# A change to a kernel

A Trainium2 kernel in Tile. Each change is traced through the code before it is run; then its result is given, and at the end why.

## The inputs

From the reference program:

~~~python
D_MODEL = 1024
BATCH = 1
SEQ = 256
DEPTH = 1
MIX_WIDTH = D_MODEL
SGU_GROUPS = 4
SGU_CH = D_MODEL // 8
SGU_WIDTH = SGU_GROUPS * SGU_CH
CHUNK = 128
DIFF_HEADS = 4
DIFF_QK_DIM = D_MODEL // 16
DIFF_V_DIM = 2 * DIFF_QK_DIM
DIFF_QK_WIDTH = DIFF_HEADS * 2 * DIFF_QK_DIM
DIFF_WIDTH = DIFF_HEADS * DIFF_V_DIM
Q_BLOCK = 128
IN_WIDTH = 2 * SGU_WIDTH + 2 * DIFF_QK_WIDTH + DIFF_WIDTH
MEM_LEN = 256
MEM_HEADS = 4
MEM_HEAD_DIM = D_MODEL // MEM_HEADS
MEM_WIDTH = MEM_HEADS * MEM_HEAD_DIM
N_GROUPS = 4
EXPERTS_PER_GROUP = 8
N_EXPERTS = N_GROUPS * EXPERTS_PER_GROUP
TOP_K = 2
D_EXPERT = D_MODEL // 2
EXPERT_BLOCK = 128
RMS_EPS = 1e-6
LN_EPS = 1e-5
DEPTH_2 = 2
N_A_LAYERS = (DEPTH_2 + 1) // 2
N_B_LAYERS = DEPTH_2 - N_A_LAYERS
HEAD_DIM = 64
MEM_WIDTH_2 = MEM_HEADS * HEAD_DIM
PRIMARY_WIDTH = D_MODEL - MEM_WIDTH_2
B_HEADS = PRIMARY_WIDTH // HEAD_DIM
CONV_CH = PRIMARY_WIDTH
CONV_WIDTH = 31
D_FF = 256 * ((8 * D_MODEL // 3 + 255) // 256)
MOBA_BLOCK = 256
def setup_inputs(seed=0):
    out = dict(first_inputs(seed))
    for name, value in second_inputs(seed + 1).items():
        if name != "x":
            out[name + "_2"] = value
    return out
def setup_inputs(seed=0):
    import zlib
    import numpy as np
    out = dict(_drawn_inputs(seed))
    spreads = {}
    factors = {'sgu_ln_b': 4.055,
     'lambda_k1': 4.47,
     'lambda_q2': 4.519,
     'norm_xq': 2.751,
     'norm_mem': 3.775,
     'b_router_group': 18.62,
     'b_router_expert': 7.278,
     'ffn1_norm_g_2': 8.0,
     'mix_norm_g_2': 8.0,
     'mem_norm_g_2': 8.0,
     'mem_q_norm_g_2': 8.0,
     'mem_k_norm_g_2': 8.0,
     'ffn2_norm_g_2': 8.0,
     'a_dw_bias_2': 33.752,
     'a_ln_g_2': 64.0,
     'a_ln_b_2': 64.0,
     'kv_norm_g_2': 36.081,
     'k_norm_g_2': 33.023,
     'b_q_norm_g_2': 40.185}
    for name, (base, spread) in spreads.items():
        noise = np.random.default_rng([zlib.crc32(name.encode()), seed]).standard_normal(out[name].shape)
        drawn = base * np.exp(spread * noise) if base else spread * noise
        out[name] = __import__('jax').numpy.asarray(drawn.astype(out[name].dtype))
    for name, factor in factors.items():
        out[name] = (out[name] * factor).astype(out[name].dtype)
    return out
~~~

## The kernel

This version passes the check below. Parts that the changes do not touch are left out, as marked.

~~~python
import math
from contextlib import ExitStack
import concourse.bass as bass
import concourse.tile as tile
from concourse import mybir
from concourse._compat import with_exitstack
from concourse.masks import make_identity
F32 = mybir.dt.float32
F32R = mybir.dt.float32r
I32 = mybir.dt.int32
AF = mybir.ActivationFunctionType
ALU = mybir.AluOpType
AX = mybir.AxisListType
PSUM = bass.MemoryType.PSUM
P = 128
D = 1024
S = 256
NEG = -1.0e30
PIECES = 4
HALF = "half"
_MAGIC = 1.5 * 2.0**23
_FREQ = [1.0 / 500000.0 ** (i / 8.0) for i in range(8)]
def _parts(x, n, bits):
    out = []
    for _ in range(n):
        m, e = math.frexp(x)
        v = math.ldexp(round(math.ldexp(m, bits)), e - bits)
        out.append(v)
        x -= v
    return out
_TURN = _parts(1.0 / (2.0 * math.pi), 4, 11)
_ROWS = [
# ... lines 33 to 37 left out
class K:
    def __init__(self, ctx, tc, a, out):
        self.tc, self.nc, self.a, self.out = tc, tc.nc, a, out
        nc = self.nc
        E = ctx.enter_context
        self.const = E(tc.tile_pool(name="const", bufs=1))
        self.small = E(tc.tile_pool(name="small", bufs=4))
        self.xs = E(tc.tile_pool(name="xs", bufs=4))
        self.rings = [(E(tc.tile_pool(name="ring", bufs=3)), 3)]
        self.ps = E(tc.tile_pool(name="ps", bufs=4, space=PSUM))
        self.ring2 = E(ExitStack())
        self.sp = None
        self.n = self.turn = 0
        self.ident = self.const.tile([P, P], F32, name="ident")
        make_identity(nc, self.ident)
        self.ones = self.const.tile([P, P], F32, name="ones")
        nc.gpsimd.memset(self.ones, 1.0)
        self.mhalf = self.const.tile([P, 16], F32, name="mhalf")
        nc.gpsimd.memset(self.mhalf, -0.5)
        self.X = self.const.tile([P, 2, D], F32, name="X")
    def name(self, s):
        self.n += 1
        return f"{s}_{self.n}"
    def mm(self, out, l, r, start, stop):
        self.nc.tensor.matmul(out, l, r, start=start, stop=stop, skip_group_check=True)
    def bank(self, tag="mm"):
        return self.ps.tile([P, 512], F32, tag=tag, name=self.name(tag), bufs=4)
    def rsqrt(self, out, in_, scale, eps, w):
        nc = self.nc
        t = self.small.tile([P, 16], F32, tag="rsq", name=self.name("rsq"))
        nc.vector.tensor_scalar(t[: in_.shape[0], :w], in_, scale, eps, op0=ALU.mult, op1=ALU.add)
        nc.gpsimd.tensor_tensor(out=out, in0=t[: in_.shape[0], :w], in1=self.mhalf[: in_.shape[0], :w], op=ALU.pow)
    def first_rows(self):
        nc, a = self.nc, self.a
        g0 = self.const.tile([16, P], F32, name="g0")
        for i, nm in enumerate(("norm_mix", "norm_mem")):
            nc.sync.dma_start(g0[8 * i : 8 * i + 8, :], a[nm].rearrange("a (r p) -> (a r) p", p=P))
        self.G0 = self.const.tile([P, 16], F32, name="G0")
        t = self.bank()
        nc.tensor.transpose(t[:, :16], g0, self.ident[:16, :16])
        nc.vector.tensor_copy(self.G0, t[:, :16])
    def rows_to_partitions(self):
        nc, a = self.nc, self.a
        g1 = self.const.tile([P, P], F32, name="g1")
        g2 = self.const.tile([32, P], F32, name="g2")
        nc.gpsimd.memset(g1, 0.0)
        nc.gpsimd.memset(g2, 0.0)
        for tile_, rows in ((g1, _ROWS), (g2, _ROWS2)):
            for nm, r, n in rows:
                src = a[nm]
                if len(src.shape) == 2:
                    src = src.rearrange("a d -> (a d)")
                nc.scalar.dma_start(tile_[r : r + n, :], src.rearrange("(r p) -> r p", p=P))
        rows = [a[nm][l : l + 1, :] for l in range(2) for nm in ("mem_q_norm_g_2", "mem_k_norm_g_2")]
        rows += [a["k_norm_g_2"].rearrange("(o d) -> o d", o=1), a["b_q_norm_g_2"]]
        for i, r in enumerate(rows):
            for h in range(2):
                nc.scalar.dma_start(g2[18 + i : 19 + i, h * 64 : h * 64 + 64], r)
        self.G = self.const.tile([P, P], F32, name="G")
        self.G2 = self.const.tile([P, 32], F32, name="G2")
# ... lines 98 to 101 left out
        nc.vector.tensor_copy(self.G2, t[:, P : P + 32])
        self.grow = {nm: r for nm, r, _ in _ROWS}
    def load(self, src, pieces=1):
        n = src.shape[1]
        v = self.raw().rearrange("p (a b) -> p a b", a=n)
        for i in range(pieces):
            c = slice(i * n // pieces, (i + 1) * n // pieces)
            self.nc.sync.dma_start(v[:, c], src[:, c])
        return v
    def raw(self):
        order = [r for r, n in self.rings for _ in range(n)]
        self.turn += 1
        return order[self.turn % len(order)].tile([P, 2048], F32, tag="raw", name=self.name("raw"))
    def split(self, v):
        nc = self.nc
        k, n = v.shape[1], v.shape[2]
        hi = self.sp.tile([P, 2048], F32R, tag="hi", name=self.name("hi"))
        lo = self.sp.tile([P, 2048], F32R, tag="lo", name=self.name("lo"))
        v = v.rearrange("p a b -> p (a b)")
        for i in range(PIECES):
            c = slice(i * 2048 // PIECES, (i + 1) * 2048 // PIECES)
            nc.scalar.activation(hi[:, c], v[:, c], AF.Copy)
            nc.vector.tensor_tensor(out=lo[:, c], in0=v[:, c], in1=hi.bitcast(F32)[:, c], op=ALU.subtract)
        return hi.rearrange("p (a b) -> p a b", a=k), lo.rearrange("p (a b) -> p a b", a=k)
    def wcols(self, w, c0, n=256, pieces=1):
        self.wcols_last = self.split(self.load(w[:, c0 : c0 + n].rearrange("(k p) n -> p k n", p=P), pieces))
        return self.wcols_last
    def wrows(self, w, r0, c0=0, n=1024):
        kk = 2048 // n
        return self.split(self.load(w[r0 : r0 + kk * P, c0 : c0 + n].rearrange("(k p) n -> p k n", p=P)))
    def xpair(self):
        return tuple(self.xs.tile([P, 8, S], F32R, tag="x", name=self.name("x")) for _ in range(2))
    def hilo(self, hi, lo, src, scale=None):
        nc = self.nc
        if scale is None:
            h = nc.scalar.activation(hi, src, AF.Copy)
            l = nc.vector.tensor_tensor(out=lo, in0=src, in1=hi.bitcast(F32), op=ALU.subtract)
        else:
            h = nc.scalar.activation(hi, src, AF.Copy, scale=scale)
            l = nc.vector.scalar_tensor_tensor(out=lo, in0=src, scalar=scale, in1=hi.bitcast(F32), op0=ALU.mult, op1=ALU.subtract)
        return h.ins, l.ins
    def xT(self, X, outs, part=range(4)):
        nc = self.nc
        for k2 in part:
            b = self.bank()
            for kk in range(2):
                for t in range(2):
                    k = 2 * k2 + kk
                    nc.tensor.transpose(b[:, kk * S + t * P : kk * S + (t + 1) * P], X[:, t, k * P : (k + 1) * P], self.ident)
            for kk in range(2):
                k = 2 * k2 + kk
                for (h, l), g in outs:
                    self.behind = self.hilo(h[:, k, :], l[:, k, :], b[:, kk * S : (kk + 1) * S], g[:, k : k + 1])
    def gain(self, nm, l=0):
        r = self.grow[nm] + 8 * l
        return self.G[:, r : r + 8]
    def stats(self, X, behind=None):
        nc = self.nc
        if behind is not None:
            with self.tc.issue_after(behind[0]):
                return self.stats(X)
        ss = self.small.tile([P, 2], F32, tag="ss", name=self.name("ss"))
        rs = self.small.tile([P, 2], F32, tag="rs", name=self.name("rs"))
        for t in range(2):
            junk = self.small.tile([P, D], F32, tag="junk", name=self.name("junk"), bufs=1)
            nc.scalar.activation(junk, X[:, t, :], AF.Square, accum_out=ss[:, t : t + 1])
        self.rsqrt(rs, ss, 1.0 / D, 1e-6, 2)
        return rs
    def tokens_to_rows(self, rs):
        nc = self.nc
        b = self.bank()
        for t in range(2):
            dg = self.small.tile([P, P], F32, tag="diag", name=self.name("diag"), bufs=2)
            nc.vector.tensor_scalar(dg, self.ident, rs[:, t : t + 1], None, op0=ALU.mult)
            self.mm(b[:, t * P : (t + 1) * P], self.ones, dg, True, True)
        o = self.small.tile([P, S], F32, tag="rsb", name=self.name("rsb"), bufs=2)
        nc.scalar.activation(o, b[:, :S], AF.Copy)
        return o
    def proj_T(self, bank, w, x, js=(0, 1), k_outer=False, more=None):
        (wh, wl), (xh, xl) = w, x
        ks = range(8)
        order = [(k, j) for k in ks for j in js] if k_outer else [(k, j) for j in js for k in ks]
        for n, (k, j) in enumerate(order):
            if n == 4 and more is not None:
                more()
            o = bank[:, j * S : (j + 1) * S]
            c = slice(j * P, (j + 1) * P)
            self.mm(o, wh[:, k, c], xh[:, k, :], k == 0 and (j == 0 or not k_outer), False)
            self.mm(o, wh[:, k, c], xl[:, k, :], False, False)
            self.mm(o, wl[:, k, c], xh[:, k, :], False, k == 7)
    def wtok(self, w, c0):
        return [self.wrows(w, 512 * kk, c0, 512) for kk in range(2)]
    def tok512(self, w, c0, x, tag="mm", pre=None, more=None):
        banks = [[self.bank(tag)] for _ in range(2)]
        for kk in range(2):
            if kk and more is not None:
                more()
            self.proj_tok(banks, pre[kk] if pre else self.wrows(w, 512 * kk, c0, 512), x, 4 * kk, 4, kk == 0, kk == 1)
        return [b[0] for b in banks]
    def proj_tok(self, banks, w, x, k0, nk, first, last, width=512, halves=None, ts=(0, 1)):
        (wh, wl), (xh, xl) = w, x
        for hf in range(len(banks[0])) if halves is None else halves:
            c = slice(hf * width, (hf + 1) * width)
            for t in ts:
                ts_ = slice(t * P, (t + 1) * P)
                o = banks[t][hf][:, :width]
                for k in range(nk):
                    self.mm(o, xh[:, k0 + k, ts_], wh[:, k, c], first and k == 0, False)
                    self.mm(o, xh[:, k0 + k, ts_], wl[:, k, c], False, False)
                    self.mm(o, xl[:, k0 + k, ts_], wh[:, k, c], False, last and k == nk - 1)
    def add_ring(self, name, n, side=None):
        pool = self.ring2.enter_context(self.tc.tile_pool(name=name, bufs=n, side=side, reuse_waits="tile"))
        self.rings.append((pool, n))
    def out_proj(self, w, x, order=(0, 1, 2, 3), ahead=None):
        nc = self.nc
        banks = [[self.bank("acc") for _ in range(2)] for _ in range(2)]
# ... lines 218 to 222 left out
        if ahead is not None:
            ahead()
        def add(hf):
            for t in range(2):
                o = self.X[:, t, hf * 512 : (hf + 1) * 512]
                nc.vector.tensor_tensor(out=o, in0=banks[t][hf], in1=o, op=ALU.add)
        yield from self.last(banks, wt, x, 2 * order[3], 2, add)
    def last(self, banks, w, x, k0, nk, add):
        self.proj_tok(banks, w, x, k0, nk, False, True, halves=(0,))
        add(0)
        self.proj_tok(banks, w, x, k0, nk, False, True, halves=(1,), ts=(0,))
        yield HALF
        self.proj_tok(banks, w, x, k0, nk, False, True, halves=(1,), ts=(1,))
        add(1)
    def turn_over(self, gen, outs):
        for v in gen:
            if v is HALF:
                self.xT(self.X, outs, range(2))
        return lambda: self.xT(self.X, outs, range(2, 4))
def softmax_rows(k, src, n, scale, pool, tag, sum_out=None):
    nc = k.nc
    mx = k.small.tile([P, 4], F32, tag="smx", name=k.name("smx"))
    nc.vector.tensor_reduce(out=mx[:, 0:1], in_=src, axis=AX.X, op=ALU.max)
    if isinstance(scale, float):
        nc.vector.tensor_scalar(mx[:, 1:2], mx[:, 0:1], -scale, None, op0=ALU.mult)
    else:
        nc.vector.tensor_scalar(mx[:, 1:2], mx[:, 0:1], scale, -1.0, op0=ALU.mult, op1=ALU.mult)
    e = pool.tile([P, S], F32, tag=tag, name=k.name(tag))
    nc.scalar.activation(e[:, :n], src, AF.Exp, bias=mx[:, 1:2], scale=scale, accum_out=mx[:, 2:3])
    nc.vector.reciprocal(mx[:, 3:4], mx[:, 2:3])
    return e, mx[:, 3:4]
def step(*gens):
    for g in gens:
        next(g, None)
def drain(*gens):
    for g in gens:
        for _ in g:
            pass
class First:
    def __init__(self, k, ctx):
        self.k = k
        E, tc = ctx.enter_context, k.tc
        k.sp = E(tc.tile_pool(name="split1", bufs=2))
        self.wb = E(tc.tile_pool(name="mixb", bufs=1))
        self.w2 = E(tc.tile_pool(name="mix2", bufs=2))
        k.rings.append((E(tc.tile_pool(name="ring1", bufs=1)), 1))
    def tmp(self, nm, *shape):
        return self.w2.tile([P, *shape], F32, tag="w2k", name=self.k.name(nm), bufs=4)
    def constants(self, w1):
        k, nc, a = self.k, self.k.nc, self.k.a
        bias = w1.tile([P, 4, S], F32, name="alibi")
# ... lines 274 to 280 left out
        self.lng = w1.tile([P, 512], F32, name="lng")
        self.lnb = w1.tile([P, 512], F32, name="lnb")
        self.sgb = w1.tile([P, 4, P], F32, name="sgb")
# ... lines 284 to 286 left out
        self.sw = w1.tile([P, 4, P], F32, name="sw")
# ... lines 288 to 290 left out
        self.lq = w1.tile([1, 4, 64], F32, name="lq")
        for i, nm in enumerate(("lambda_q1", "lambda_k1", "lambda_q2", "lambda_k2")):
            nc.scalar.dma_start(self.lq[:, i, :], a[nm])
        k.rows_to_partitions()
    def lam(self, w1):
        k, nc, lq = self.k, self.k.nc, self.lq
        lm = w1.tile([1, 8], F32, name="lm")
        lp = w1.tile([1, 2, 64], F32, name="lp")
# ... lines 299 to 306 left out
        self.nlam = w1.tile([P, 1], F32, name="nlam")
        nc.vector.tensor_copy(self.nlam, b[:, 0:1])
    def head(self, h):
        k, nc, w2 = self.k, self.k.nc, self.w2
# ... lines 311 to 316 left out
        s = w2.tile([P, 2, 3 * P], F32, tag="ds", name=k.name("ds"))
        st = k.small.tile([P, 4, 2, 2], F32, tag="dst", name=k.name("dst"))
# ... lines 319 to 336 left out
        pT = w2.tile([P, 3, P], F32, tag="pT", name=k.name("pT"))
# ... lines 338 to 344 left out
        o = w2.tile([P, 2, P], F32, tag="do", name=k.name("do"))
# ... lines 346 to 355 left out
    def memory(self, m, mrs):
# ... lines 357 to 359 left out
        self.mkT = self.wb.tile([P, 8, S], F32, name="mkT")
        self.mv = self.wb.tile([P, 2, D], F32, name="mv")
# ... lines 362 to 370 left out
        for hf in range(2):
# ... lines 372 to 405 left out
    def run(self, sec):
        k, nc, a, tc = self.k, self.k.nc, self.k.a, self.k.tc
        X, w2 = k.X, self.w2
        w_in = a["w_in"][0]
        pool = tc.tile_pool(name="mixa", bufs=1, side="right")
        w1 = pool.__enter__()
        x = k.xpair()
        k.xT(X, [(x, k.G0[:, 0:8])])
        uT = w1.tile([P, 4, S], F32, name="uT")
        banks = [k.bank() for _ in range(2)]
        k.proj_T(banks[0], k.wcols(w_in, 0, pieces=4), x, k_outer=True)
        rs = k.stats(X)
        k.proj_T(banks[1], k.wcols(w_in, 256), x, (0,))
        rsb = k.tokens_to_rows(rs)
        rsb2 = rsb[:, None, :].broadcast_to([P, 2, S])
        self.rs8 = k.small.tile([P, 2], F32, tag="rs8", name="rs8")
# ... lines 422 to 429 left out
        vn = w1.tile([P, 2, 512], F32, name="vn")
        for t in range(2):
            v, sq = self.tmp("gv", 4, P), self.tmp("gsq", 4, P)
            st = k.small.tile([P, 16], F32, tag="gst", name=k.name("gst"))
# ... lines 434 to 445 left out
        M = k.load(a["mem"][0].rearrange("(t p) d -> p t d", p=P))
        self.qT = w1.tile([P, 4, S], F32, name="qT")
        self.kT = w1.tile([P, 4, S], F32, name="kT")
# ... lines 449 to 459 left out
        self.val = w1.tile([P, 2, 512], F32, name="val")
# ... lines 461 to 467 left out
        at = {2 * h + d: [] for h in range(4) for d in (0, 2, 3, 5)}
        for h in range(4):
            for d in (0, 2, 3, 5):
                at.setdefault(2 * h + d, []).append(heads[h])
        for i in range(12):
            step(*at.get(i, []))
            step(mem)
            if i == 1:
                wt = k.bank()
                swT = w1.tile([P, 4, P], F32, name="swT")
# ... lines 478 to 480 left out
            if i in (3, 5):
                g2 = (i - 3) // 2
                b = k.bank()
                for gg in range(2):
                    for t in range(2):
                        g = 2 * g2 + gg
                        k.mm(b[:, gg * S + t * P : gg * S + (t + 1) * P], vn[:, t, g * P : (g + 1) * P], swT[:, g, :], True, True)
                sg = self.tmp("sg", 2, 2, P)
                nc.vector.tensor_tensor(out=sg, in0=b.rearrange("p (g t c) -> p g t c", g=2, t=2),
# ... lines 490 to 494 left out
        drain(k.out_proj(a["w_out"][0], cat))
        pool.__exit__(None, None, None)
        k.add_ring("ring2", 4, "right")
        other = sec.mem_kv(0, w2)
# ... lines 499 to 503 left out
        def query(h):
            b = k.bank()
            k.proj_T(b, k.wcols(a["w_q_mem"][0], 256 * h), x, k_outer=h == 0)
            q = self.tmp("mq", 2, S)
            nc.scalar.activation(q, b.rearrange("p (a b) -> p a b", a=2), AF.Copy)
            heads.append(self.mem_head(h, q, rs16, "acc" if h < 2 else "mm"))
        rs = k.stats(X)
        rs16 = k.small.tile([P, 2], F32, tag="rs16", name="rs16")
# ... lines 512 to 526 left out
        step(out, heads[3])
        drain(out)
C = 64
class Moe:
    def __init__(self, k):
        self.k = k
    def route(self, w1, other):
        k, nc, a = self.k, self.k.nc, self.k.a
        X = k.X
        rev = w1.tile([P, 36], F32, name="rev")
        nc.gpsimd.iota(rev[:, :4], pattern=[[-1, 4]], base=4, channel_multiplier=0, allow_small_or_imprecise_dtypes=True)
        nc.gpsimd.iota(rev[:, 4:], pattern=[[-1, 32]], base=32, channel_multiplier=0, allow_small_or_imprecise_dtypes=True)
        self.iota = k.const.tile([P, P], F32, name="iota")
        nc.gpsimd.iota(self.iota, pattern=[[1, P]], base=0, channel_multiplier=0, allow_small_or_imprecise_dtypes=True)
        up = w1.tile([P, P], F32, name="up")
        nc.gpsimd.affine_select(out=up, in_=k.ones, pattern=[[1, P]], base=0, channel_multiplier=-1, compare_op=ALU.is_gt, fill=0.0)
        wr = w1.tile([P, 8, 36], F32, name="wr")
        nc.gpsimd.dma_start(wr[:, :, :4], a["w_router_group"][0].rearrange("(k p) n -> p k n", p=P))
        nc.gpsimd.dma_start(wr[:, :, 4:], a["w_router_expert"][0].rearrange("(k p) n -> p k n", p=P))
        br = w1.tile([P, 36], F32, name="br")
# ... lines 547 to 565 left out
        L = w1.tile([P, 2, 36], F32, name="L")
# ... lines 567 to 574 left out
        def bc(v, *shape):
            return v.broadcast_to([P, *shape])
        def first_max(x, n, mx, oh, rv):
            nc.vector.tensor_reduce(out=mx, in_=x, axis=AX.X, op=ALU.max)
            tt(out=oh, in0=x, in1=bc(mx[:, :, None], 2, n), op=ALU.is_equal)
            tt(out=oh, in0=oh, in1=bc(rv[:, None, :], 2, n), op=ALU.mult)
            nc.vector.tensor_reduce(out=f, in_=oh, axis=AX.X, op=ALU.max)
            tt(out=oh, in0=oh, in1=bc(f[:, :, None], 2, n), op=ALU.is_equal)
        def vec(nm, *shape):
            return w1.tile([P, *shape], F32, name=nm)
# ... lines 585 to 603 left out
        rb = k.bank()
        k.mm(rb[:, 0:32], up, A[:, 0, :], True, True)
        k.mm(rb[:, 32:64], k.ones, A[:, 0, :], False, False)
        k.mm(rb[:, 32:64], up, A[:, 1, :], False, True)
        k.mm(rb[:, 64:96], k.ones, A[:, 0, :], False, False)
        k.mm(rb[:, 64:96], k.ones, A[:, 1, :], False, True)
        self.slot = k.const.tile([P, 2, 32], F32, name="r_slot")
        nc.vector.scalar_tensor_tensor(out=self.slot, in0=rb[:, :64].rearrange("p (t e) -> p t e", t=2), scalar=1.0, in1=A,
# ... lines 612 to 615 left out
        self.most = k.const.tile([P, 1], I32, name="most")
# ... lines 617 to 625 left out
        self.W = k.const.tile([P, 2, 32], F32, name="r_W")
        tt(out=self.W, in0=o1, in1=o2, op=ALU.add)
    def onehot(self, w2, slot, n, j0=0):
        k, nc = self.k, self.k.nc
        c = S // n if n > 1 else P
        oh = w2.tile([P, 2, S], F32R, tag="oh", name=k.name("oh"))[:, :, : n * c]
        for t in range(2):
            nc.vector.tensor_tensor(out=oh[:, t, :].rearrange("p (e j) -> p e j", e=n), in0=slot[:, t, :, None].broadcast_to([P, n, c]),
                                    in1=self.iota[:, None, :c].broadcast_to([P, n, c]), op=ALU.is_equal)
        return oh
    def gather(self, w2, oh):
        k, nc = self.k, self.k.nc
        g = k.gain("norm_ffn")
        n = oh.shape[2]
        xg = w2.tile([P, 8, S], F32, tag="xg", name=k.name("xg"))[:, :, :n]
        for k2 in range(4):
            b = k.bank()
            for kk in range(2):
                i = 2 * k2 + kk
                for t in range(2):
                    for j, tx in enumerate((self.th, self.tl)):
                        k.mm(b[:, kk * n : (kk + 1) * n], tx[:, t, i * P : (i + 1) * P], oh[:, t, :], t == 0 and j == 0, t == 1 and j == 1)
            i = 2 * k2
            nc.vector.tensor_tensor(out=xg[:, i : i + 2, :], in0=b[:, : 2 * n].rearrange("p (a b) -> p a b", a=2),
                                    in1=g[:, i : i + 2][:, :, None].broadcast_to([P, 2, n]), op=ALU.mult)
        return xg
    def scatter_side(self, w2, oh, W):
        k, nc = self.k, self.k.nc
        b = k.bank()
        ohf = oh.bitcast(F32)
        for t in range(2):
            nc.tensor.transpose(b[:, t * P : (t + 1) * P], ohf[:, t, :], k.ident)
        n = W.shape[2]
        for t in range(2):
            k.mm(b[:, S : S + n], ohf[:, t, :], W[:, t, :], t == 0, t == 1)
        ohT = w2.tile([P, S], F32R, tag="ohT", name=k.name("ohT"))
        ws = w2.tile([P, 1], F32, tag="ws", name=k.name("ws"))
        nc.scalar.activation(ohT, b[:, :S], AF.Copy)
        for j in range(n):
            p = slice(j * (P // n), (j + 1) * (P // n))
            nc.vector.tensor_copy(ws[p, :], b[p, S + j : S + j + 1])
        return ohT, ws
    def hidden(self, w2, gb, ub):
        k, nc = self.k, self.k.nc
        h = w2.tile([P, 512], F32, tag="mh", name=k.name("mh"))
        nc.scalar.activation(h, gb, AF.Silu)
        nc.vector.tensor_tensor(out=h, in0=h, in1=ub, op=ALU.mult)
        return h
    def hidden_T(self, w2, h):
        k, nc = self.k, self.k.nc
        hb = k.bank()
        for f in range(4):
            nc.tensor.transpose(hb[:, f * P : (f + 1) * P], h[:, f * P : (f + 1) * P], k.ident)
        hT = w2.tile([P, 4, P], F32, tag="mhT", name=k.name("mhT"))
        nc.scalar.activation(hT, hb.rearrange("p (f s) -> p f s", f=4), AF.Copy)
        return hT
    def combine(self, w2, y, ohT, ws):
        k, nc = self.k, self.k.nc
        yh = w2.tile([P, D], F32R, tag="yh", name=k.name("yh"))
        yl = w2.tile([P, D], F32R, tag="yl", name=k.name("yl"))
        for hf in range(2):
            c = slice(hf * 512, (hf + 1) * 512)
            k.hilo(yh[:, c], yl[:, c], y[hf], ws)
        def go(halves=(0, 1)):
            for hf in halves:
                c = slice(hf * 512, (hf + 1) * 512)
                for t in range(2):
                    b = k.bank("acc")
                    k.mm(b, ohT[:, t * P : (t + 1) * P], yh[:, c], True, False)
                    k.mm(b, ohT[:, t * P : (t + 1) * P], yl[:, c], False, True)
                    nc.vector.tensor_tensor(out=k.X[:, t, c], in0=b, in1=k.X[:, t, c], op=ALU.add)
        return go
    def load(self, w, half, rows, pool=None):
        src = w[half * rows * P : (half + 1) * rows * P, :].rearrange("(k p) n -> p k n", p=P)
        if pool is None:
            return self.k.load(src)
        t = self.k.xs.tile([P, 8, S], F32, tag="x", name=self.k.name("oraw"))
        v = t.rearrange("p a b -> p (a b)").rearrange("p (a b) -> p a b", a=rows)
        self.k.nc.sync.dma_start(v, src)
        return v
    def pair(self, w2, e, xg, side, pending):
        k, nc, a = self.k, self.k.nc, self.k.a
        o = (e % 4) * C
        banks = []
        for nm in ("w_gate", "w_up"):
            b = k.bank()
            for half in range(2):
                w = [self.load(a[nm][0, e + j], half, 4) for j in range(2)]
                for i in range(4):
                    kk = 4 * half + i
                    for j in range(2):
                        k.mm(b[j * C : (j + 1) * C, :], xg[:, kk, o + j * C : o + (j + 1) * C], w[j][:, i, :], kk == 0, kk == 7)
            banks.append(b)
        h = self.hidden(w2, *banks)
        if pending is not None:
            pending()
        hT = self.hidden_T(w2, h)
        y = [k.bank("acc") for _ in range(2)]
        for hf in range(2):
            w = [k.load(a["w_down"][0, e + j, :, hf * 512 : (hf + 1) * 512].rearrange("(k p) n -> p k n", p=P)) for j in range(2)]
            for f in range(4):
                for j in range(2):
                    k.mm(y[hf][j * C : (j + 1) * C, :], hT[:, f, j * C : (j + 1) * C], w[j][:, f, :], f == 0, f == 3)
        return self.combine(w2, y, *side)
    def overflow(self, w2):
        k, nc, a, tc = self.k, self.k.nc, self.k.a, self.k.tc
        most = nc.values_load(self.most[0:1, 0:1], min_val=0, max_val=S)
        with tc.If(most > C):
            with tc.For_i(0, 32, 1) as e:
                se = w2.tile([P, 2, 1], F32, tag="se", name=k.name("se"))
                we = w2.tile([P, 2, 1], F32, tag="we", name=k.name("we"))
                nc.vector.tensor_copy(se, self.slot[:, :, bass.ds(e, 1)])
                nc.vector.tensor_copy(we, self.W[:, :, bass.ds(e, 1)])
                for r in range(2):
                    nc.vector.tensor_scalar(se, se, -float(C if r == 0 else P), None, op0=ALU.add)
                    oh = self.onehot(w2, se, 1)
                    xg = self.gather(w2, oh)
                    ohT, ws = self.scatter_side(w2, oh, we)
                    banks = []
                    for nm in ("w_gate", "w_up"):
                        b = k.bank()
                        for half in range(2):
                            w = self.load(a[nm][0, bass.ds(e, 1)].rearrange("o k n -> (o k) n"), half, 4)
                            for i in range(4):
                                k.mm(b, xg[:, 4 * half + i, :], w[:, i, :], half + i == 0, half + i == 4)
                        banks.append(b)
                    hT = self.hidden_T(w2, self.hidden(w2, *banks))
                    y = [k.bank("acc") for _ in range(2)]
                    for half in range(2):
                        w = self.load(a["w_down"][0, bass.ds(e, 1)].rearrange("o k n -> (o k) n"), half, 2)
                        for i in range(2):
                            for hf in range(2):
                                k.mm(y[hf], hT[:, 2 * half + i, :], w[:, i, hf * 512 : (hf + 1) * 512], half + i == 0, half + i == 2)
                    self.combine(w2, y, ohT, ws)()
    def run(self):
        k, nc, tc = self.k, self.k.nc, self.k.tc
        with ExitStack() as ctx:
            w2 = ctx.enter_context(tc.tile_pool(name="moe2", bufs=2, reuse_waits="tile"))
            k.rings.append((ctx.enter_context(tc.tile_pool(name="ring3", bufs=4, reuse_waits="tile")), 4))
            pending = None
            for q in range(8):
                oh = self.onehot(w2, self.slot[:, :, 4 * q : 4 * q + 4], 4)
                xg = self.gather(w2, oh)
                for p in range(2):
                    e = 4 * q + 2 * p
                    side = self.scatter_side(w2, oh[:, :, p * P : (p + 1) * P], self.W[:, :, e : e + 2])
                    pending = self.pair(w2, e, xg, side, pending)
                if q == 2:
                    pending()
                    pending = None
                    self.overflow(w2)
        del k.rings[1:]
        k.ring2.close()
        return pending
class Ffn:
    def __init__(self, k, w2, wg, wu, wd):
        self.k, self.w2, self.w = k, w2, (wg, wu, wd)
        self.pre = None
    def ahead(self):
        self.pre = [self.k.wcols(w, 0) for w in self.w[:2]]
    def run(self, x, more, stats, ahead=None):
        k, w2, nc = self.k, self.w2, self.k.nc
# ... lines 788 to 790 left out
        xh, xl = x
        def products(o, ws, kk, j, i, start):
            f = slice(j * P, (j + 1) * P)
            wh, wl = ws[i]
            k.mm(o, wh[:, kk, f], xh[:, kk, :], start, False)
            k.mm(o, wh[:, kk, f], xl[:, kk, :], False, False)
            k.mm(o, wl[:, kk, f], xh[:, kk, :], False, kk == 7)
        def gate_up(ws, j):
            b = k.bank()
            for i in range(2):
                for kk in range(8):
                    products(b[:, i * S : (i + 1) * S], ws, kk, j, i, kk == 0)
            return b
        def weights(c):
            return [k.wcols(w, 256 * c) for w in (wg, wu)]
        def hidden(banks):
            hh = w2.tile([P, 2, S], F32R, tag="hh", name=k.name("hh"))
            hl = w2.tile([P, 2, S], F32R, tag="hl", name=k.name("hl"))
            for j in range(2):
                g = w2.tile([P, S], F32, tag="g", name=k.name("g"), bufs=3)
                nc.vector.tensor_tensor(out=g, in0=banks[j][:, :S], in1=rsb, op=ALU.mult)
                nc.scalar.activation(g, g, AF.Silu)
                nc.vector.tensor_tensor(out=g, in0=g, in1=banks[j][:, S:], op=ALU.mult)
                k.hilo(hh[:, j, :], hl[:, j, :], g)
            return hh, hl
        def down(c, h):
            k.proj_tok(acc, k.wrows(wd, 256 * c), h, 0, 2, c == 0, False)
        def add(hf):
            for t in range(2):
                o = k.X[:, t, hf * 512 : (hf + 1) * 512]
                nc.vector.scalar_tensor_tensor(out=o, in0=acc[t][hf], scalar=half[:, t : t + 1], in1=o, op0=ALU.mult, op1=ALU.add)
        ws = self.pre or weights(0)
        b0 = [k.bank() for _ in range(2)]
        for kk in range(8):
            if kk == 2:
                more()
            for j in range(2):
                for i in range(2):
                    products(b0[j][:, i * S : (i + 1) * S], ws, kk, j, i, kk == 0 and i == 0)
        ws = weights(1)
        rs = stats()
        half = k.small.tile([P, 2], F32, tag="half", name=k.name("half"))
        nc.vector.tensor_scalar(half, rs, 0.5, None, op0=ALU.mult)
        yield
        b1 = [gate_up(ws, 0)]
        rsb = k.tokens_to_rows(rs)
        h = hidden(b0)
        b1.append(gate_up(ws, 1))
        prev = hidden(b1)
        down(0, h)
        yield
        for c in range(2, nch):
            ws = weights(c)
            h = hidden([gate_up(ws, j) for j in range(2)])
            down(c - 1, prev)
            prev = h
            yield
        w = k.wrows(wd, 256 * (nch - 1))
        if ahead is not None:
            ahead()
        yield from k.last(acc, w, prev, 0, 2, add)
def head_norm(k, pool, v, src, scale):
    nc = k.nc
    n = v.shape[1]
    sq = pool.tile([P, n, 64], F32, tag=f"hsq{n}", name=k.name("hsq"))
    st = k.small.tile([P, 32], F32, tag="hst", name=k.name("hst"))
    nc.scalar.activation(sq.rearrange("p h d -> p (h d)"), src, AF.Square, scale=scale)
    nc.scalar.activation(v.rearrange("p h d -> p (h d)"), src, AF.Copy, scale=scale)
    nc.vector.tensor_reduce(out=st[:, :n], in_=sq, axis=AX.X, op=ALU.add)
    k.rsqrt(st[:, 16 : 16 + n], st[:, :n], 1.0 / 64, 1e-6, n)
    nc.vector.tensor_tensor(out=v, in0=v, in1=st[:, 16 : 16 + n][:, :, None].broadcast_to([P, n, 64]), op=ALU.mult)
class Second:
    def __init__(self, k):
        self.k = k
        self.kv = []
    def mem_kv(self, l, w2):
        k, nc, a, w1 = self.k, self.k.nc, self.k.a, self.k.const
        M = k.load(a["mem_2"][0].rearrange("(t p) d -> p t d", p=P))
# ... lines 869 to 876 left out
        kT = w1.tile([P, 2, S], F32, name=f"nkT{l}")
        v = w1.tile([P, 2, S], F32, name=f"nv{l}")
        gg = w1.tile([P, 1], F32, name=f"ngg{l}")
        nc.vector.tensor_tensor(out=gg, in0=k.G2[:, 18 + 2 * l : 19 + 2 * l], in1=k.G2[:, 19 + 2 * l : 20 + 2 * l], op=ALU.mult)
        kk = w2.tile([P, 2, 4, 64], F32, tag="nk", name=k.name("nk"), bufs=1)
# ... lines 882 to 889 left out
        nc.scalar.activation(kT, pt.rearrange("p (i t) -> p i t", i=2), AF.Copy, scale=gg)
        self.kv.append((kT, v))
    def mem_attention(self, l, banks, rs, cat):
        k, nc, w2 = self.k, self.k.nc, self.w2
        kT, v = self.kv[l]
        q = w2.tile([P, 2, 4, 64], F32, tag="nk", name=k.name("nq"), bufs=1)
# ... lines 896 to 902 left out
        qT = w2.tile([P, 2, S], F32, tag="nqT", name=k.name("nqT"), bufs=1)
        nc.scalar.activation(qT, pt.rearrange("p (i t) -> p i t", i=2), AF.Copy)
        yield
        for i in range(2):
# ... lines 907 to 914 left out
            for j in range(2):
# ... lines 916 to 919 left out
                pT = w2.tile([P, 2, S], F32, tag="npT", name=k.name("npT"))
# ... lines 921 to 930 left out
    def softmax(self, src, n):
        e, rc = softmax_rows(self.k, src, n, 0.125, self.w2, "ne")
        self.k.nc.vector.tensor_scalar(e[:, :n], e[:, :n], rc, None, op0=ALU.mult)
        return e
    def conv_weights(self, c1):
        k, nc, a = self.k, self.k.nc, self.k.a
        src = a["a_dw_kernel_2"][0].rearrange("w o c -> w (o c)")
        self.wc = c1.tile([P, 6, 32], F32, name="wc")
        self.mask = c1.tile([P, 32], F32, name="cmask")
        nc.vector.tensor_reduce(out=self.mask, in_=k.ident.rearrange("p (s c) -> p c s", s=4), axis=AX.X, op=ALU.add)
        for half in range(2):
# ... lines 942 to 951 left out
    def conv(self, c1, x, more, cat, pre):
        k, nc, a = self.k, self.k.nc, self.k.a
        w_in = a["a_w_in_2"][0]
        h = c1.tile([P, 6, 288], F32, name="ch")
        y = c1.tile([P, 6, S], F32, name="cy")
# ... lines 957 to 959 left out
        def shifted(i0):
            h4 = c1.tile([P, 2, 4, 284], F32, tag="ch4", name=k.name("ch4"), bufs=2)
            for s in range(4):
                for b in range(4):
                    nc.scalar.dma_start(h4[32 * s : 32 * s + 32, :, b, :], h[32 * b : 32 * b + 32, i0 : i0 + 2, s : s + 284])
            h4s[i0], h4s[i0 + 1] = h4[:, 0], h4[:, 1]
        def taps(i):
            w = c1.tile([P, 4, 8, 32], F32, tag="wst", name=k.name("wst"), bufs=2)
            nc.gpsimd.tensor_tensor(out=w.rearrange("p g j c -> p (g j) c"), in0=self.wc[:, i, :, None].broadcast_to([P, 32, 32]),
                                    in1=self.mask[:, None, :].broadcast_to([P, 32, 32]), op=ALU.mult)
            return w
        def conv_pe(i, w):
            bk = k.bank()
            for j in range(8):
                for b in range(4):
                    k.mm(bk[32 * b : 32 * b + 32, :S], w[:, b, j, :], h4s[i][:, b, 4 * j : 4 * j + S], j == 0, j == 7)
            nc.scalar.activation(y[:, i, :], bk[:, :S], AF.Identity, bias=k.G2[:, i : i + 1])
        def glu(c, ba, bg):
            g = c1.tile([P, 2, S], F32, tag="cg", name=k.name("cg"))
            u = c1.tile([P, 2, S], F32, tag="cu", name=k.name("cu"))
            nc.vector.tensor_tensor(out=g, in0=bg.rearrange("p (a b) -> p a b", a=2), in1=rsb2, op=ALU.mult)
            nc.scalar.activation(g, g, AF.Sigmoid)
            nc.vector.tensor_tensor(out=u, in0=ba.rearrange("p (a b) -> p a b", a=2), in1=rsb2, op=ALU.mult)
            nc.vector.tensor_tensor(out=h[:, 2 * c : 2 * c + 2, 30:286], in0=u, in1=g, op=ALU.mult)
            shifted(2 * c)
# ... lines 985 to 1011 left out
        mean = c1.tile([P, S], F32, name="cmean")
# ... lines 1013 to 1022 left out
        rv = k.small.tile([P, 2], F32, tag="rs", name="crs")
# ... lines 1024 to 1031 left out
    def rope_tables(self, w1):
        k, nc, a = self.k, self.k.nc, self.k.a
        pi = w1.tile([P, 2], I32, name="pos_i")
        for t in range(2):
            nc.scalar.dma_start(pi[:, t : t + 1], a["positions_2"][0:1, t * P : (t + 1) * P].rearrange("o p -> p o"))
        gr = w1.tile([P, 2, 16], F32, name="rope_g")
        nc.scalar.dma_start(gr[:, 0, :], a["k_norm_g_2"].rearrange("(o d) -> o d", o=1)[:, :16].broadcast_to([P, 16]))
        nc.scalar.dma_start(gr[:, 1, :], a["b_q_norm_g_2"][:, :16].broadcast_to([P, 16]))
        fr = w1.tile([P, 8], F32, name="freq")
# ... lines 1041 to 1043 left out
        for i in range(2):
            g = w1.tile([P, 1], F32, name=f"rope_pg{i}")
# ... lines 1046 to 1051 left out
        pf = w1.tile([P, 2], F32, name="pos_f")
        nc.gpsimd.tensor_copy(pf, pi)
        ang = w1.tile([P, 2, 8], F32, name="ang")
        tt(out=ang, in0=pf[:, :, None].broadcast_to([P, 2, 8]), in1=fr[:, None, :].broadcast_to([P, 2, 8]), op=ALU.mult)
        ah = w1.tile([P, 2, 8], F32R, name="ang_h")
        al = w1.tile([P, 2, 8], F32, name="ang_l")
# ... lines 1058 to 1060 left out
        p = w1.tile([P, n, 16], F32, name="turn_p")
        r = w1.tile([P, n, 16], F32, name="turn_r")
# ... lines 1063 to 1069 left out
        f = w1.tile([P, 2, 16], F32, name="turns")
        q = w1.tile([P, 2, 16], F32, name="turns_r")
# ... lines 1072 to 1077 left out
        sc = w1.tile([P, 2, 2, 8], F32, name="sincos")
        nc.scalar.activation(sc.rearrange("p i t f -> p i (t f)"), f, AF.Sin, scale=6.283185)
        yield
        self.tab = w1.tile([P, 2, 2, 2, 2, 8], F32, name="rope_tab")
# ... lines 1082 to 1086 left out
    def rope(self, w1, v, t, which):
        k, nc = self.k, self.k.nc
        n = v.shape[1]
        r = w1.tile([P, 2, n, 16], F32, tag=f"rope{n}", name=k.name("rope"), bufs=2)
        tt = nc.vector.tensor_tensor
        for j in range(2):
            tb = self.tab[:, which, j, t].rearrange("p a f -> p (a f)")
            tt(out=r[:, j], in0=v[:, :, :16], in1=tb[:, None, :].broadcast_to([P, n, 16]), op=ALU.mult)
        tt(out=v[:, :, 0:8], in0=r[:, 1, :, 0:8], in1=r[:, 0, :, 8:16], op=ALU.subtract)
        tt(out=v[:, :, 8:16], in0=r[:, 1, :, 8:16], in1=r[:, 0, :, 0:8], op=ALU.add)
    def heads(self, w1, banks, h0, rs, which, dst):
# ... lines 1098 to 1100 left out
        for t in range(2):
            v = w1.tile([P, n, 64], F32, tag=f"bk{n}", name=k.name("bk"), bufs=2)
# ... lines 1103 to 1112 left out
    def keys(self, w1, x, rs):
        k, a = self.k, self.k.a
        self.kT = w1.tile([P, 6, S], F32, name="bkT")
        g1 = self.heads(w1, k.tok512(a["w_kv_2"], 0, x), 0, rs, 0, self.kT)
        step(g1)
        banks = [[k.bank()] for _ in range(2)]
        k.proj_tok(banks, k.wcols(a["w_kv_2"], 512), x, 0, 8, True, True, 256)
        g2 = self.heads(w1, [b[0][:, :S] for b in banks], 8, rs, 0, self.kT)
        step(g2)
        yield
        yield
        drain(g1, g2)
    def values(self, w1, x, rs):
        k, nc, a = self.k, self.k.nc, self.k.a
        self.v = w1.tile([P, 2, 768], F32, name="bv")
# ... lines 1128 to 1139 left out
    def head_pair(self, w1, i, cat):
# ... lines 1141 to 1154 left out
        for j in range(2):
# ... lines 1156 to 1159 left out
            pT = w1.tile([P, 3 * P], F32, tag="bpT", name=k.name("bpT"), bufs=3)
# ... lines 1161 to 1170 left out
    def attention(self, w1, x, more, xk, rsk, w_o, pre, ahead):
        k, nc, a = self.k, self.k.nc, self.k.a
        w = a["b_w_in_2"][0]
        self.qT = w1.tile([P, 6, S], F32, name="bqT")
# ... lines 1175 to 1200 left out
    def run(self, pending):
        k, nc, a, tc = self.k, self.k.nc, self.k.a, self.k.tc
        X = k.X
        with ExitStack() as ctx:
            E = ctx.enter_context
            k.sp = E(tc.tile_pool(name="split2", bufs=3, reuse_waits="tile"))
            w1 = E(tc.tile_pool(name="sec1", bufs=1, reuse_waits="tile"))
            self.w2 = w2 = E(tc.tile_pool(name="sec2", bufs=2, reuse_waits="tile"))
            F = {(n, l): Ffn(k, w2, *(a[f"ffn{n}_w_{m}_2"][l] for m in ("gate", "up", "down"))) for n in (1, 2) for l in (0, 1)}
            fg = w1.tile([P, 8], F32, name="fg")
# ... lines 1211 to 1218 left out
            def both():
                r1 = k.stats(X, k.behind)
                with tc.issue_after(k.behind[1]):
                    for t in range(2):
                        nc.vector.scalar_tensor_tensor(out=X[:, t, :], in0=X[:, t, :], scalar=r1[:, t : t + 1], in1=fgr, op0=ALU.mult, op1=ALU.mult)
                rs = k.stats(X)
                nc.vector.tensor_tensor(out=rs, in0=rs, in1=r1, op=ALU.mult)
                return rs
            def stats():
                return k.stats(X, k.behind)
            pre = []
            with tc.tile_pool(name="conv1", bufs=1, reuse_waits="tile") as c1:
# ... lines 1231 to 1242 left out
            b1 = E(tc.tile_pool(name="sec1b", bufs=1, reuse_waits="tile"))
# ... lines 1244 to 1246 left out
            self.identr = b1.tile([P, P], F32R, name="identr")
            nc.scalar.activation(self.identr, k.ident, AF.Copy)
            m = b1.tile([P, P], F32, name="maskf")
            self.maskr = b1.tile([P, P], F32R, name="maskr")
# ... lines 1251 to 1258 left out
            def shared():
                rsk.append(k.stats(X, k.behind))
                return rsk[0]
# ... lines 1262 to 1272 left out
            more = k.turn_over(out, [(x, k.gain("ffn2_norm_g_2", 1))])
            def store(hf):
                c = slice(hf * 512, (hf + 1) * 512)
                for t in range(2):
                    nc.sync.dma_start(k.out[0, t * P : (t + 1) * P, c], X[:, t, c])
# ... lines 1278 to 1281 left out
@with_exitstack
def body(ctx, tc, a, out):
    k = K(ctx, tc, a, out)
    nc = tc.nc
# ... lines 1286 to 1296 left out
def kernel(**inputs):
# ... lines 1298 to 1302 left out
    for name, v in inputs.items():
        v = np.ascontiguousarray(v)
        arrays[f"in_{name}_dram"] = v
        aps[name] = nc.dram_tensor(f"in_{name}_dram", v.shape, mybir.dt.from_np(v.dtype), kind="ExternalInput").ap()
    out = nc.dram_tensor("out_0_dram", (1, S, D), F32, kind="ExternalOutput").ap()
# ... lines 1308 to 1312 left out
~~~

## The check

Each version is built for the chip and then run in the instruction-level simulator with its race detector on. The run must end, and the outputs must be finite and agree with the reference within bounds. A version can fail by a data race, a semaphore race, a deadlock, NaN or inf, wrong values, a read of memory that it has not written, or a refusal by the build. The simulator fills memory that was never written with NaN and refuses most reads of bytes that still belong to an earlier tile. Tile gives a tile its slot at its first write; tiles of one tag take their slots in the order in which the code first writes them, while other ready work may be reordered; a deadlock over slots is found when the kernel is built.

## Change 1, to the kernel above

~~~diff
--- before.py
+++ after.py
@@ -1,5 +1,6 @@
 import math
 from contextlib import ExitStack
+from itertools import chain
 import concourse.bass as bass
 import concourse.tile as tile
 from concourse import mybir
@@ -527,6 +528,7 @@
         step(out, heads[3])
         drain(out)
 C = 64
+RING3 = 4
 class Moe:
     def __init__(self, k):
         self.k = k
@@ -695,22 +697,31 @@
                     k.mm(b, ohT[:, t * P : (t + 1) * P], yl[:, c], False, True)
                     nc.vector.tensor_tensor(out=k.X[:, t, c], in0=b, in1=k.X[:, t, c], op=ALU.add)
         return go
-    def load(self, w, half, rows, pool=None):
+    def load(self, w, half, rows, own=False):
         src = w[half * rows * P : (half + 1) * rows * P, :].rearrange("(k p) n -> p k n", p=P)
-        if pool is None:
+        if not own:
             return self.k.load(src)
         t = self.k.xs.tile([P, 8, S], F32, tag="x", name=self.k.name("oraw"))
         v = t.rearrange("p a b -> p (a b)").rearrange("p (a b) -> p a b", a=rows)
         self.k.nc.sync.dma_start(v, src)
         return v
-    def pair(self, w2, e, xg, side, pending):
-        k, nc, a = self.k, self.k.nc, self.k.a
+    def weights(self, e):
+        a = self.k.a
+        for nm in ("w_gate", "w_up"):
+            for half in range(2):
+                for j in range(2):
+                    yield self.load(a[nm][0, e + j], half, 4)
+        for hf in range(2):
+            for j in range(2):
+                yield self.k.load(a["w_down"][0, e + j, :, hf * 512 : (hf + 1) * 512].rearrange("(k p) n -> p k n", p=P))
+    def pair(self, w2, e, xg, side, pending, ws):
+        k = self.k
         o = (e % 4) * C
         banks = []
-        for nm in ("w_gate", "w_up"):
+        for _ in range(2):
             b = k.bank()
             for half in range(2):
-                w = [self.load(a[nm][0, e + j], half, 4) for j in range(2)]
+                w = [next(ws), next(ws)]
                 for i in range(4):
                     kk = 4 * half + i
                     for j in range(2):
@@ -722,7 +733,7 @@
         hT = self.hidden_T(w2, h)
         y = [k.bank("acc") for _ in range(2)]
         for hf in range(2):
-            w = [k.load(a["w_down"][0, e + j, :, hf * 512 : (hf + 1) * 512].rearrange("(k p) n -> p k n", p=P)) for j in range(2)]
+            w = [next(ws), next(ws)]
             for f in range(4):
                 for j in range(2):
                     k.mm(y[hf][j * C : (j + 1) * C, :], hT[:, f, j * C : (j + 1) * C], w[j][:, f, :], f == 0, f == 3)
@@ -745,14 +756,14 @@
                     for nm in ("w_gate", "w_up"):
                         b = k.bank()
                         for half in range(2):
-                            w = self.load(a[nm][0, bass.ds(e, 1)].rearrange("o k n -> (o k) n"), half, 4)
+                            w = self.load(a[nm][0, bass.ds(e, 1)].rearrange("o k n -> (o k) n"), half, 4, True)
                             for i in range(4):
                                 k.mm(b, xg[:, 4 * half + i, :], w[:, i, :], half + i == 0, half + i == 4)
                         banks.append(b)
                     hT = self.hidden_T(w2, self.hidden(w2, *banks))
                     y = [k.bank("acc") for _ in range(2)]
                     for half in range(2):
-                        w = self.load(a["w_down"][0, bass.ds(e, 1)].rearrange("o k n -> (o k) n"), half, 2)
+                        w = self.load(a["w_down"][0, bass.ds(e, 1)].rearrange("o k n -> (o k) n"), half, 2, True)
                         for i in range(2):
                             for hf in range(2):
                                 k.mm(y[hf], hT[:, 2 * half + i, :], w[:, i, hf * 512 : (hf + 1) * 512], half + i == 0, half + i == 2)
@@ -760,20 +771,22 @@
     def run(self):
         k, nc, tc = self.k, self.k.nc, self.k.tc
         with ExitStack() as ctx:
+            k.rings.append((ctx.enter_context(tc.tile_pool(name="ring3", bufs=RING3, reuse_waits="tile")), RING3))
             w2 = ctx.enter_context(tc.tile_pool(name="moe2", bufs=2, reuse_waits="tile"))
-            k.rings.append((ctx.enter_context(tc.tile_pool(name="ring3", bufs=4, reuse_waits="tile")), 4))
             pending = None
+            pre = []
+            ahead = self.weights(0)
+            for _ in range(min(12, sum(n for _, n in k.rings))):
+                pre.append(next(ahead))
+            self.overflow(w2)
             for q in range(8):
                 oh = self.onehot(w2, self.slot[:, :, 4 * q : 4 * q + 4], 4)
                 xg = self.gather(w2, oh)
                 for p in range(2):
                     e = 4 * q + 2 * p
                     side = self.scatter_side(w2, oh[:, :, p * P : (p + 1) * P], self.W[:, :, e : e + 2])
-                    pending = self.pair(w2, e, xg, side, pending)
-                if q == 2:
-                    pending()
-                    pending = None
-                    self.overflow(w2)
+                    ws = chain(pre, ahead) if e == 0 else self.weights(e)
+                    pending = self.pair(w2, e, xg, side, pending, ws)
         del k.rings[1:]
         k.ring2.close()
         return pending
~~~

### Trace

1. The diff, hunk by hunk.
- Import: `chain` comes from itertools.
- Constant: `RING3 = 4` at module level.
- `Moe.load`: parameter `pool=None` becomes `own=False`. The branch that takes an `xs` tile (tag `"x"`, [P,8,256] F32, 8 KiB per partition) runs when `own` is true.
- `weights(e)`: a new generator of 12 raw loads, 8 for gate/up and 4 for down.
- `pair`: takes `ws` and replaces its list loads by `[next(ws), next(ws)]`. Locals `nc` and `a` go.
- `overflow`: its two loads pass `True`, so they leave the rings for `xs`.
- `run`: `ring3` opens before `moe2`. Up to 12 loads are issued first, `overflow` runs before the q loop, the `q == 2` flush goes, and pair 0 gets `chain(pre, ahead)`.

2. Names. `pair` now has `k` only. Its body uses `k.bank`, `k.mm`, `self.hidden`, `self.hidden_T`, `self.combine`, `w2`, `o` and `C`, with no `nc` or `a` left in it. `weights` defines its own `a` and takes `e` as an argument. `load` is called positionally as `(…, half, 4, True)`, which binds `own`. In `pair`'s route `own` is False, so `self.k.load(src)` runs as before. Names close.

3. Does the generator yield in the order `pair` consumes? Generator: gate half 0 j 0, j 1; gate half 1 j 0, j 1; the same four for up; then down hf 0 j 0, j 1 and hf 1 j 0, j 1. Consumer: for gate, half 0 takes two, half 1 takes two; up the same; then hf 0 and hf 1 take two each. That is 8 + 4 = 12 on both sides, so `next` never meets an exhausted generator. Shapes: gate pieces are [P,4,512], indexed `w[j][:, i, :]` with i below 4. Down pieces have 512 rows, so k = 4 and 512 columns, indexed by f below 4. They match.

4. How many tiles are prefetched, and into which slots? `k.rings` holds `ring` (3), `ring2` (4, from `add_ring("ring2", 4, "right")`) and `ring3` (4). Whether `ring1` (1) is still listed depends on lines of `body` that are left out. The sum is 11 or 12, and `min(12, …)` takes 11 or 12. `raw` picks `order[self.turn % len(order)]`, and len(order) equals that sum, so that many consecutive loads visit each entry once: 3 from `ring`, 4 from `ring2`, 4 from `ring3`. No pool receives more prefetched tiles than it has slots.

5. Do those loads need a slot whose reader comes later? Earlier raw tiles in `ring` and `ring2` are read by code traced before `Moe.run`. A generator suspended across `run` while holding a raw tile would already have cost the old code a slot, since its pairs drew from the same pools. Within pair 0, with 11 prefetched, the 12th load is drawn by the last `next(ws)` at hf = 1. It lands in the pool of tile 0, whose oldest tile is tile 0. Tile 0 is read by the gate half 0 matmuls, which are earlier in the code. No cycle appears there. A middle pair (e = 14) and the last (e = 30) draw lazily, two at a time, with the same order of loads and matmuls as the old list comprehension.

6. Overflow against the held ring slots. All ring slots now stay occupied across `tc.If(most > C)`, since their readers are in pair 0 after it. If overflow still used `self.k.load`, its first load would wait for pair 0's matmuls, which follow it: a deadlock. Both calls in overflow pass `True`, at gate/up and at down, and nothing else there calls `raw`: `gather`, `scatter_side`, `hidden`, `hidden_T` and `combine` use `w2` and PSUM only. That question closes at `t = self.k.xs.tile(...)`.

7. Are there free `xs` slots? The pool has `bufs=4` for tag `"x"`. Holders from First (the `x` pair and perhaps `cat`) have their last readers before `Moe`. `self.th` and `self.tl` are created in left-out lines of `route`; at [P,2,1024] they are also 8 KiB and could lie in `xs`. They are read by `gather` up to q = 7, so they would hold 2 slots, leaving 2. Each `oraw` is read by the matmuls right after its load and by nothing later. First trip, e = 0, r = 0: six tiles (gate 2, up 2, down 2) rotate over two slots. The last trip, e = 31, r = 1, is the same. Any further holder that outlives `route` would have to be unseen, and the printed code shows none; this cannot be closed fully.

8. Legality of the `xs` load. For rows = 4, `v` is [P,4,512]; for rows = 2 it is [P,2,1024]; both are 2048 elements. The source is `[512,512]` rows `half*512…` or `[256,1024]` rows `half*256…`, rearranged to the same shape. Both sides are F32, so no cast occurs on the SP queue; the Trainium skill ties a casting DMA to GpSimd, and this is plain. The matmul gets F32 `xg` and F32 `w`, as with the ring tile. The whole tile is written before it is read, and reuse of a slot carries Tile's own waits.

9. Values read by overflow at the earlier place. `self.most`, `self.slot`, `self.W` and `self.iota` are written in `route`; `gather` reads `th`, `tl` and the gain, also not written by any pair. `se` and `we` are written in the loop. So none of these inputs came from q = 0 to 2. It adds into `k.X`, and `gather` does not read `X`, so adding the overflow tokens first only changes the rounding order. Routing is finished by then, so later selections cannot shift.

10. The removed flush. `pending(); pending = None` existed before overflow so that `combine`'s `yh`, `yl` and `ohT` (two slots per tag) were not held during it. Now no pair has run, `pending` is None, and overflow calls `combine(...)()` at once. Pending then chains unbroken from e = 0 to e = 30 and is returned. With one deferred `go`, `side` for the next pair needs a second `ohT`: held = 1 old + 1 new = 2, within `bufs=2`. The next `yh` and `yl` come after `pending()` in `pair`. At old q = 3 the chain ran in this same state.

11. PSUM. Overflow: two "mm" banks for gate and up, one for `hidden_T`, short ones for gather and scatter; "acc" has 2 for `y`, freed by `hilo`, then one per add. Four of each suffice. Every group starts on its own bank (`half + i == 0`), unchanged.

12. Pool order. `ring3` is 4 × 8 KiB = 32 KiB and `moe2` is unchanged, so the total is equal, and the ExitStack closes `moe2` then `ring3`, in stack order. `reuse_waits="tile"` keeps the waits on older tiles under both. The prefetch may overlay First's pools; their readers are earlier in the code.

13. DMAs in flight across the If and the loop's back edge. The prefetch is issued on SP before `values_load`, and its tiles are read after the loop. The back edge drains and resets semaphores, and Tile generates those waits itself. Nothing here bypasses Tile, since no `tile_critical` or hand-made semaphore is added. How the builder treats an outstanding DMA at loop entry is not visible.

14. Weighing. No printed line gives a fault. The riskiest new access is overflow's load while every ring slot is held; `t = self.k.xs.tile([P, 8, S], F32, tag="x", …)` closes it, with unseen `xs` holders as the remaining doubt. If that failed, the build would find a deadlock. The forecast is a pass.

Verdict before the run: it passes the check (chance of passing: 82 in 100).

### Result

The version passed the check.

## Why change 1 passed

A near version deadlocked:

~~~text
DeadlockException: Deadlock detected!
Tile raw_352_2806 (needed by I-2734, BassTileConditionalBlock from kernel.py::744) is waiting for a slot of tag 'raw' of pool 'ring2' (bufs=4); all of that tag's slots are held by raw_328_2696, raw_329_2698, raw_330_2700, raw_331_2702.
If the tiles on a line above must be live at the same time, raise bufs= for their tag or give some of them another tag.
  line 1321, in kernel: with tile.TileContext(nc) as tc:
~~~

From that version to this one:

~~~diff
--- before.py
+++ after.py
@@ -529,5 +529,5 @@
         drain(out)
 C = 64
-RING3 = 5
+RING3 = 4
 class Moe:
     def __init__(self, k):
@@ -698,7 +698,7 @@
                     nc.vector.tensor_tensor(out=k.X[:, t, c], in0=b, in1=k.X[:, t, c], op=ALU.add)
         return go
-    def load(self, w, half, rows, pool=None):
+    def load(self, w, half, rows, own=False):
         src = w[half * rows * P : (half + 1) * rows * P, :].rearrange("(k p) n -> p k n", p=P)
-        if pool is None:
+        if not own:
             return self.k.load(src)
         t = self.k.xs.tile([P, 8, S], F32, tag="x", name=self.k.name("oraw"))
@@ -757,5 +757,5 @@
                         b = k.bank()
                         for half in range(2):
-                            w = self.load(a[nm][0, bass.ds(e, 1)].rearrange("o k n -> (o k) n"), half, 4)
+                            w = self.load(a[nm][0, bass.ds(e, 1)].rearrange("o k n -> (o k) n"), half, 4, True)
                             for i in range(4):
                                 k.mm(b, xg[:, 4 * half + i, :], w[:, i, :], half + i == 0, half + i == 4)
@@ -764,5 +764,5 @@
                     y = [k.bank("acc") for _ in range(2)]
                     for half in range(2):
-                        w = self.load(a["w_down"][0, bass.ds(e, 1)].rearrange("o k n -> (o k) n"), half, 2)
+                        w = self.load(a["w_down"][0, bass.ds(e, 1)].rearrange("o k n -> (o k) n"), half, 2, True)
                         for i in range(2):
                             for hf in range(2):
~~~

The risk is a load inside `overflow` taking a ring slot while the prefetched tiles hold all of them. `pre` fills every entry of `k.rings`, and the readers of those tiles are the matmuls of pair 0, which the code writes after `self.overflow(w2)`. What keeps it right is the `True` on both loads in `overflow`: they take `self.k.xs.tile([P, 8, S], F32, tag="x", ...)` and claim no ring slot.

The near version lacks that `True`. Its message says raw_352, needed by the conditional block, waits for `ring2`, whose four slots are held by raw_328 to raw_331. The names agree. With twelve prefetched tiles, raw_328 to raw_339, `overflow` then takes 12 names (se, we, oh, xg, four banks, the scatter bank, ohT, ws, the gate bank), so its first load is raw_352, the thirteenth, back in the pool of the first. That fits 3 + 4 + 5 = 12 entries.

`RING3 = 4` gives 11 entries and 11 prefetched tiles, so every slot is still held; that edit alone likely cures nothing (not run). In the kernel before change 1 the same ring loads were safe because `overflow` came after the pairs of q = 0 to 2, with all earlier ring readers written before it. The rule comes from the message and from the order of the code.

On a chip. No chip run of this version is shown, and a pass in the simulator leaves that open.

The trace in hindsight. The forecast was right. Step 6 decided it: it named the deadlock that ring loads in `overflow` would cause, and the `True` that avoids it.

Step 11 is false in "Every group starts on its own bank": `gather` puts two groups (kk = 0 and 1) in one bank, one after the other in disjoint columns, and `scatter_side` shares a bank between transposes and a matmul group. Nothing breaks by it.

Step 4's "The sum is 11 or 12" is settled by the near message: 11 here. Step 7 guessed at `th`, `tl` and the holders of `xs` from left-out lines; the pass shows that slots sufficed, not who holds them. Step 10's reason for the old flush is a guess. Step 13's doubt about how the builder treats loads in flight at loop entry is settled by the pass; nothing printed shows that the loop itself was run.

To carry over. When loads are prefetched ahead of a block that uses the same slots, count the slots held across the block and, if the prefetched tiles hold all of them and their readers come after the block, check that every load inside it draws from another pool or tag.
